# A change to a kernel

A Trainium2 kernel in raw Bass. Each change is traced through the code before it is run; then its result is given, and at the end why.

## The inputs

From the reference program:

~~~python
D_MODEL = 2048
BATCH = 1
SEQ = 512
DEPTH = 1
MIX_W = D_MODEL
POOL_W = MIX_W // 4
POOL_WINDOWS = (2, 4, 8, 16)
POOL_GROUP = POOL_W // len(POOL_WINDOWS)
GLA_W = MIX_W // 4
GLA_HEADS = 4
GLA_DV = GLA_W // GLA_HEADS
GLA_DK = GLA_DV // 2
GLA_RANK = 16
GLA_GATE_NORM = 16.0
GLA_CHUNK = 64
NSA_W = MIX_W // 2
NSA_HEAD_DIM = 64
NSA_HEADS = NSA_W // NSA_HEAD_DIM
NSA_GROUPS = 4
NSA_KV_W = NSA_GROUPS * NSA_HEAD_DIM
CMP_BLOCK = 32
CMP_STRIDE = 16
CMP_HIDDEN = 256
SLC_BLOCK = 64
N_SELECT = 16
WINDOW = 512
NSA_QBLOCK = 32
FORCE_BONUS = 100.0
FFN_HIDDEN = -(-8 * D_MODEL // (3 * 256)) * 256
EPS = 1e-6
IN_SIZES = (
    POOL_W,
    GLA_HEADS * GLA_DK,
    GLA_HEADS * GLA_DK,
    GLA_W,
    GLA_W,
    GLA_RANK,
    NSA_W,
    NSA_KV_W, NSA_KV_W,
    NSA_KV_W, NSA_KV_W,
    NSA_KV_W, NSA_KV_W,
    NSA_HEADS * 3,
)
IN_W = sum(IN_SIZES)
kernel_name = 'hybrid_pool_gla_nsa_block'
_drawn_inputs = setup_inputs
def setup_inputs(seed: int = 0) -> dict:
    key = jax.random.key(seed)
    ks = jax.random.split(key, 20)
    f32 = jnp.float32
    nrm = lambda k, shape, scale: jax.random.normal(k, shape, f32) * scale
    L, D = DEPTH, D_MODEL
    return {
        'x': nrm(ks[0], (BATCH, SEQ, D), 1.0),
        'c': nrm(ks[1], (BATCH, D), 1.0),
        'norm_mix_gain': 1.0 + nrm(ks[2], (L, D), 0.05),
        'norm_ffn_gain': 1.0 + nrm(ks[3], (L, D), 0.05),
        'w_mod': nrm(ks[4], (L, D, 6 * D), 0.5 * D ** -0.5),
        'b_mod': nrm(ks[5], (L, 6 * D), 0.02),
        'w_in': nrm(ks[6], (L, D, IN_W), D ** -0.5),
        'w_out': nrm(ks[7], (L, MIX_W, D), MIX_W ** -0.5),
        'pool_w': nrm(ks[8], (L, len(POOL_WINDOWS), POOL_GROUP, POOL_GROUP), POOL_GROUP ** -0.5),
        'pool_scale': 1.0 + nrm(ks[9], (L, POOL_W), 0.1),
        'gla_w_gk_up': nrm(ks[10], (L, GLA_RANK, GLA_HEADS * GLA_DK), GLA_RANK ** -0.5),
        'gla_b_gk': nrm(ks[11], (L, GLA_HEADS * GLA_DK), 0.02),
        'gla_norm_gain': 1.0 + nrm(ks[12], (L, GLA_DV), 0.05),
        'nsa_q_gain': 1.0 + nrm(ks[13], (L, NSA_HEAD_DIM), 0.05),
        'nsa_k_gain': 1.0 + nrm(ks[14], (L, 3, NSA_HEAD_DIM), 0.05),
        'nsa_cmp_pos': nrm(ks[15], (L, 2, CMP_BLOCK, NSA_HEAD_DIM), 0.02),
        'nsa_cmp_w1': nrm(ks[16], (L, 2, CMP_BLOCK * NSA_HEAD_DIM, CMP_HIDDEN), (CMP_BLOCK * NSA_HEAD_DIM) ** -0.5),
        'nsa_cmp_w2': nrm(ks[17], (L, 2, CMP_HIDDEN, NSA_HEAD_DIM), CMP_HIDDEN ** -0.5),
        'w_ffn_in': nrm(ks[18], (L, D, 2 * FFN_HIDDEN), D ** -0.5),
        'w_ffn_out': nrm(ks[19], (L, FFN_HIDDEN, D), FFN_HIDDEN ** -0.5),
    }
def setup_inputs(seed=0):
    import zlib
    import numpy as np
    out = dict(_drawn_inputs(seed))
    spreads = {}
    factors = {'norm_mix_gain': 4.135,
     'norm_ffn_gain': 3.877,
     'pool_scale': 4.072,
     'gla_w_gk_up': 3.573,
     'gla_b_gk': 38.889,
     'gla_norm_gain': 8.0,
     'nsa_q_gain': 8.0,
     'nsa_k_gain': 8.0,
     'nsa_cmp_pos': 34.26}
    for name, (base, spread) in spreads.items():
        noise = np.random.default_rng([zlib.crc32(name.encode()), seed]).standard_normal(out[name].shape)
        drawn = base * np.exp(spread * noise) if base else spread * noise
        out[name] = jnp.asarray(drawn.astype(out[name].dtype))
    for name, factor in factors.items():
        out[name] = (out[name] * factor).astype(out[name].dtype)
    return out
~~~

## The kernel

This version passes the check below. Parts that the changes do not touch are left out, as marked.

~~~python
from contextlib import ExitStack
import numpy as np
import concourse.bass as bass
from concourse import mybir
P = 128
D = 2048
S = 512
T = S // P
KD = D // P
U = 512
FFN = -(-8 * D // (3 * 256)) * 256
FG = FFN // (4 * P)
H, G, DH = 16, 4, 64
R = H // G
NCMP = 32
CST = 16
LH = 4
LEVELS = (64, 32, 16, 8, 4, 2, 1)
# ... lines 19 to 32 stand in the diff
ACT = mybir.ActivationFunctionType
AX = mybir.AxisListType
class Chain:
    def __init__(self, eng, sem):
        self.eng, self.sem, self.n, self.off = eng, sem, 0, 0
    def __call__(self, ins):
        self.n += 1
        ins.then_inc(self.sem, 1)
        self.eng.wait_ge(self.sem, self.off + self.n)
    def enter(self, i, per):
        self.start, self.per, self.off = self.n, per, i * per
    def leave(self, count):
        assert self.n - self.start == self.per, (self.n - self.start, self.per)
        self.n, self.off = self.start + count * self.per, 0
def layer_kernel(nc, xt, wstream, mstream, vecs, rows, tabs, cmp_tab, up, pool_w, w1, w2, out):
    with ExitStack() as ctx:
        def sem(name):
            return ctx.enter_context(nc.semaphore(name))
        place = [16512]
        def at(name, shape, dt=F32, offset=None):
            size = int(np.prod(shape[1:])) * 4
            if offset is None:
                offset = place[0]
                place[0] += -(-size // 32) * 32
            assert offset + size <= 229344, name
            return nc.alloc_sbuf_tensor_at(name, shape, dt, offset=offset)
        raw = at("raw", [P, RAW, U])
        whi = at("whi", [P, SPLIT, U], F32R)
        wlo = at("wlo", [P, SPLIT, U], F32R)
        ident = at("ident", [P, P])
        ones = at("ones", [P, P])
        vec = at("vec", [P, V_END])
        cact = at("cact", [P, KD])
        modc = at("modc", [P, 96])
        acol = at("acol", [P, KD])
        ss = at("ss", [P, 16])
        rstd = at("rstd", [P, 16])
        pbase = place[0]
        KB = 1024
        xs_base = pbase + 56 * KB
# ... lines 73 to 82 left out
        xs = at("xs", [P, 2, G, 544], F32, xs_base)
# ... lines 84 to 97 left out
        hmH = at("hmH", [P, KD, S], F32R, abase)
        hmL = at("hmL", [P, KD, S], F32R, abase + KD * S * 4)
        xT = at("xT", [P, KD, S], F32, pbase)
        xsq = at("xsq", [P, 2, S], F32, pbase + KD * S * 4)
# ... lines 102 to 108 stand in the diff
        qd[1], kd[1] = at("qd1", [P, 2, S]), at("kd1", [P, 2, S])
        gsq = at("gsq", [P, T, S], F32, pbase + 32 * KB)
        poolD = at("poolD", [P, 4, S], F32, pbase + 24 * KB)
        place[0] = pbase + 40 * KB
# ... lines 113 to 153 left out
        huL = at("huL", [P, 4, S], F32R, pbase + 4 * (KD * S + 4 * S))
        x1sq = at("x1sq", [P, 2, S], F32, tab_base)
        fvar = at("fvar", [P, S], F32, tab_base + 4 * 2 * S)
        gsil = at("gsil", [P, 2, S], F32, tab_base + 4 * 3 * S)
        hfull = at("hfull", [P, 2, S], F32, tab_base + 4 * 5 * S)
# ... lines 159 to 164 stand in the diff
        x_landed, small_landed = [sem(f"x_landed{i}") for i in range(4)], sem("small_landed")
        act_own, dve_own = sem("act_own"), sem("dve_own")
        sq_ready, sq_summed, var_ready, std_ready = sem("sq_ready"), sem("sq_summed"), sem("var_ready"), sem("std_ready")
        xn_ready = sem("xn_ready")
        cact_ready = sem("cact_ready")
        mod_used, mod_summed, hm_ready = sem("mod_used"), sem("mod_summed"), sem("hm_ready")
        mod_pe, mod_read, hm_full, hm_hi = (sem(n) for n in ("mod_pe", "mod_read", "hm_full", "hm_hi"))
        gla_const, nsa_const, dist_landed = sem("gla_const"), sem("nsa_const"), sem("dist_landed")
# ... lines 173 to 177 left out
        o_squared, o_copied, g_silu = sem("o_squared"), sem("o_copied"), sem("g_silu")
        pool_pe, pool_act = sem("pool_pe"), sem("pool_act")
        xs_shift, bd_zeroed, c_saved, c_gt, c_hid, c_hsaved, c_out, c_dve, c_act = (
            sem(n) for n in ("xs_shift", "bd_zeroed", "c_saved", "c_gt", "c_hid", "c_hsaved", "c_out", "c_dve", "c_act"))
        qk_var, qk_std, qk_norm = (sem(n) for n in ("qk_var", "qk_std", "qk_norm"))
        n_qk, n_tr, n_trs = sem("n_qk"), sem("n_tr"), sem("n_trs")
        s_psum, s_saved, p_ready, pt_psum, pt_saved, pv_done = (sem(n) for n in (
            "s_psum", "s_saved", "p_ready", "pt_psum", "pt_saved", "pv_done"))
        cs_psum, cs_ready, cp_ready, cpt_psum, cpt_saved, cpv_done, o_saved = (sem(n) for n in (
            "cs_psum", "cs_ready", "cp_ready", "cpt_psum", "cpt_saved", "cpv_done", "o_saved"))
        m_psum, m_hi, m_lo, mixed = sem("m_psum"), sem("m_hi"), sem("m_lo"), sem("mixed")
        x1_landed, x1_ready, x1_sq, x1_summed, u_ready, f_var, f_std, f_v, f_hi, f_ready = (sem(n) for n in (
            "x1_landed", "x1_ready", "x1_sq", "x1_summed", "u_ready", "f_var", "f_std", "f_v", "f_hi", "f_ready"))
        gate_done, gate_saved, up_saved, h_hi, h_lo, y_done, y_added = (sem(n) for n in (
# ... lines 192 to 198 stand in the diff
                if wait:
                    sp.wait_ge(unit_ready, 2 * j - 6)
                sp.dma_start(raw[:, 2 * slot:2 * slot + 2, :].rearrange("p a b -> p (a b)"),
                             wstream[bass.ds(j * P, P), :]).then_inc(raw_landed[slot], 16)
            def load_mod(m, slot, wait=True, shared=False):
                if wait:
                    sp.wait_ge(mod_used, m - 3)
                    if shared:
                        sp.wait_ge(mod_pe, m - 3)
                sp.dma_start(modw[:, slot, :], mstream[bass.ds(m * P, P), :]).then_inc(mod_landed[slot], 16)
            sp.dma_start(vec[:, :], vecs).then_inc(small_landed, 16)
            sp.dma_start(ident[:, :], tabs[:, 0:P]).then_inc(small_landed, 16)
            sp.dma_start(ones[:, :], tabs[:, P:2 * P]).then_inc(small_landed, 16)
# ... lines 212 to 227 stand in the diff
            with sp.Fori(0, 4) as i:
                for s in range(4):
                    load_units(4 * i + 58 + s, (s + 2) % 4)
                    load_mod(8 * i + 64 + 2 * s, 2 * s % 4)
# ... lines 232 to 258 left out
        def _(pool):
            def low_parts(first, stop):
                with pool.Fori(first, stop) as i:
                    for r in range(8):
                        s = r % SPLIT
                        pool.wait_ge(unit_hi, 8 * i + r + 1)
                        nc.gpsimd.tensor_tensor(wlo[:, s, :], raw[:, r, :], whi[:, s, :].bitcast(F32),
                                                ALU.subtract).then_inc(unit_ready, 1)
            TT = nc.gpsimd.tensor_tensor
            def low_part(u):
# ... lines 269 to 275 stand in the diff
                q_gain = row[:, R_QG:R_QG + DH].unsqueeze(1).to_broadcast([P, T * R, DH])
                TT(qn[:, :, :].rearrange("p t (r d) -> p (t r) d", d=DH),
                   q_tok[:, bass.ds(g, 1), :, :].rearrange("p g t (r d) -> p (g t r) d", d=DH), q_gain, ALU.mult)
# ... lines 279 to 296 left out
        def used(u):
            return u + SPLIT
        @block.tensor
        def _(pe):
            def passes(acc, xa, xb, wa, wb, x_stationary, first, last):
                for n, (xo, wo) in enumerate(((xa, wa), (xb, wa), (xa, wb))):
                    lhs, rhs = (xo, wo) if x_stationary else (wo, xo)
                    ins = nc.tensor.matmul(acc, lhs, rhs, start=first and n == 0, stop=last and n == 2)
                return ins
            def token_block(u0, xH, xL, nk, bank, free, after, shifted):
                for k in range(nk):
                    s = k % SPLIT
                    pe.wait_ge(unit_ready, u0 + (k + 1))
                    for t in range(T):
# ... lines 311 to 317 stand in the diff
                        if t == T - 1:
                            ins.then_inc(unit_used, 1)
# ... lines 320 to 357 stand in the diff
                                 stop=k == KD - 1).then_inc(sq_summed, 1)
            def square_pair(d):
                sum_squares(2 * d)
                sum_squares(2 * d + 1)
# ... lines 362 to 369 stand in the diff
                for j in range(4):
# ... lines 371 to 390 stand in the diff
                ins.then_inc(pe_gla, 1)
# ... lines 392 to 475 left out
            def beside(n):
                if n == 0:
                    gate_inputs()
                elif n < 5:
                    level_part(0, n - 1)
                elif 10 <= n < 38:
                    level_part(1 + (n - 10) // 4, (n - 10) % 4)
                elif n == 39:
                    decayed_keys()
                elif 40 <= n < 44:
                    linear_attention(n - 40)
                elif 48 <= n < 52:
                    pool_windows(n - 48)
                elif 52 <= n < 56:
                    pool_mix(n - 52)
                elif 66 <= n < 74:
                    compress(0, 2 * (n - 66))
                elif n == 75:
                    pe.wait_ge(c_hsaved, 1)
                    pe.wait_ge(w2_landed, 16)
                    for m in range(2):
                        ins = nc.tensor.matmul(ps[:, 6, 0:DH], hid[:, m, :], w2s[:, 0, m, :], start=m == 0, stop=m == 1)
                    ins.then_inc(c_out, 1)
                elif n == 78:
                    pe.wait_ge(c_dve, 1)
                    nc.tensor.transpose(ps[:, 7, 0:P], kcn[:, :, :].rearrange("p a b -> p (a b)"),
                                        ident[:, :]).then_inc(c_out, 1)
                elif 79 <= n < 87:
                    compress(1, 2 * (n - 79))
                elif 88 <= n < 92:
                    g = n - 88
                    pe.wait_ge(c_act, g + 1)
                    pe.wait_ge(c_dve, 2)
                    for m in range(2):
                        ins = nc.tensor.matmul(ps[:, 6 + g % 2, 0:DH], hrep[:, m, :], w2s[:, 1, m, :],
                                               start=m == 0, stop=m == 1)
                    ins.then_inc(c_out, 1)
                elif n in (100, 106, 112, 118):
                    if n == 100:
# ... lines 515 to 526 stand in the diff
            NU = len(units)
            with pe.Fori(0, G) as g:
# ... lines 529 to 673 left out
        def _(act):
            A = nc.scalar.activation
            def split(rounds, first, stop):
                for k in range(first, stop):
                    if k % 2 == 0:
                        act.wait_ge(raw_landed[k % 8 // 2], 16 * rounds + 16 * (k // 8 + 1))
                    act.wait_ge(unit_used, 8 * rounds + (k + 1))
                    A(whi[:, k % SPLIT, :], raw[:, k % 8, :], ACT.Copy).then_inc(unit_hi, 1)
            act.wait_ge(small_landed, 48)
            A(cact[:, :], vec[:, V_C:V_C + KD], ACT.Silu).then_inc(cact_ready, 1)
            for k in range(KD):
# ... lines 685 to 687 left out
                    act.wait_ge(sq_summed, k - 1)
# ... lines 689 to 733 stand in the diff
                    ins = A(q_tok[:, 2 * (i - 6):2 * (i - 5), t, :], ps[:, t, :].rearrange("p (g d) -> p g d", g=2),
                            ACT.Copy)
                ins.then_inc(proj_saved, 1)
# ... lines 737 to 745 left out
            def beside(n):
# ... lines 747 to 776 left out
                elif n == 46:
                    act.wait_ge(var_ready, 2)
                    A(rstd[:, :], ss[:, :], ACT.Sqrt).then_inc(std_ready, 1)
                elif 48 <= n < 52:
                    g = n - 48
                    act.wait_ge(pool_pe, g + 1)
                    A(poolD[:, g, :], ps[:, 4 + g, :], ACT.Copy).then_inc(pool_act, 1)
                    A(g_tok[:, g, :], g_tok[:, g, :], ACT.Silu).then_inc(g_silu, 1)
                elif 52 <= n < 56:
                    g = n - 52
                    act.wait_ge(pool_pe, 5 + g)
                    A(poolT[:, g, :], ps[:, 4 + g, :], ACT.Copy,
                      scale=vec[:, V_PSC + g:V_PSC + g + 1]).then_inc(pool_act, 1)
# ... lines 790 to 815 left out
                elif n == 102:
                    act.wait_ge(qk_var, 1)
                    A(rk[:, :, :], rk[:, :, :], ACT.Sqrt).then_inc(qk_std, 1)
                elif n == 120:
# ... lines 820 to 834 stand in the diff
            act.wait_ge(qk_var, 3)
            A(rq[:, 1, :], rq[:, 1, :], ACT.Sqrt).then_inc(qk_std, 1)
            units = [(t, r, b) for t in range(T) for r in range(R) for b in range(2)]
            with act.Fori(0, G) as g:
                act.wait_ge(kz_zeroed, 1)
                for a in range(2):
                    half = slice(a * 64, (a + 1) * 64)
# ... lines 842 to 845 left out
                for b in range(2):
                    act.wait_ge(n_tr, 4 * g + b + 3)
                    for a in range(2):
                        half = slice(a * 64, (a + 1) * 64)
# ... lines 850 to 879 left out
            for k in range(KD):
                if k < 4:
                    src = poolT[:, k, :]
                else:
                    act.wait_ge(m_psum, k - 3)
                    src = ps[:, 4 + k % 4, :]
# ... lines 886 to 950 left out
        def _(dve):
            own = Chain(dve, dve_own)
            V = nc.vector
            V.memset(rstd[:, :], 0.0).then_inc(unit_used, SPLIT)
            V.memset(macc[:, :], 0.0).then_inc(mod_read, 1)
            dve.wait_ge(mod_read, 1)
# ... lines 957 to 963 stand in the diff
                ins = V.scalar_tensor_tensor(out=macc[:, :], in0=src, scalar=scal, in1=macc[:, :],
                                             op0=ALU.mult, op1=ALU.add)
                if e == 0:
                    own(ins)
                else:
                    ins.then_inc(mod_used, 1)
                    dve.wait_ge(mod_used, 8 * q + (d + 1))
            def add_mod(q):
# ... lines 972 to 1025 stand in the diff
                                vec[:, bass.ds(V_B + 32 + 4 * (q - 8), 4)], ALU.add).then_inc(mod_read, 1)
                dve.wait_ge(mod_read, q + 2)
# ... lines 1028 to 1076 left out
            def copies(l):
                for t in range(T):
                    dve.wait_ge(lev_att, 4 * l + t + 1)
                    mask = gmask[:, l:l + 1, :].bitcast(U32).to_broadcast([P, LH, P])
                    src = ps[:, 4 + t, :].rearrange("p (h i) -> p h i", h=LH)
# ... lines 1082 to 1126 left out
            dve.wait_ge(std_ready, 2)
            own(V.reciprocal(rstd[:, :], rstd[:, :]))
            dve.wait_ge(o_copied, T)
            for t in range(T):
                o = v_tok[:, t, :].rearrange("p (h d) -> p h d", h=LH)
                own(V.tensor_tensor(o, o, rstd[:, 4 * t:4 * t + 4].unsqueeze(2).to_broadcast([P, LH, P]), ALU.mult))
                own(V.tensor_tensor(o, o, row[:, R_GLA:R_GLA + P].unsqueeze(1).to_broadcast([P, LH, P]), ALU.mult))
                dve.wait_ge(g_silu, t + 1)
# ... lines 1135 to 1144 stand in the diff
            dve.wait_ge(dve_gla, 6)
            for v in range(2):
                if v:
                    dve.wait_ge(c_hid, 1)
                for i in range(16):
                    src = xs[:, v, :, 2 * i:2 * i + 512].rearrange("p g (n s) -> p g n s", s=CST)[:, :, :, 0]
                    V.tensor_scalar(gt[:, i, :].rearrange("p (g n) -> p g n", g=G), src,
                                    vec[:, V_POS + 16 * v + i:V_POS + 16 * v + i + 1], None, ALU.add).then_inc(c_gt, 1)
# ... lines 1153 to 1340 left out
def shape_tables():
# ... lines 1342 to 1344 left out
    for w in POOL_WINDOWS:
        inside = (s_ <= t_) & (s_ > t_ - w)
        own = (s_ == t_).astype(np.float32)
# ... lines 1348 to 1359 left out
    cmp_tab = bias.reshape(T, P, H * NCMP).transpose(1, 0, 2).reshape(P, T * H * NCMP)
    return tabs, slopes, np.ascontiguousarray(cmp_tab)
def lay_out(a):
    w_in, w_out, w_f, w_y = a["w_in"][0], a["w_out"][0], a["w_ffn_in"][0], a["w_ffn_out"][0]
# ... lines 1364 to 1377 stand in the diff
    gate = [column_tile(w_f, c) for c in range(4 * FG)]
    up = [column_tile(w_f, 4 * FG + c) for c in range(4 * FG)]
    def down(g):
        return np.concatenate([column_tile(w_y[4 * P * g:4 * P * (g + 1)], d) for d in range(KD)])
# ... lines 1382 to 1388 left out
    parts.append(down(FG - 1))
# ... lines 1390 to 1404 stand in the diff
        "xt": a["x"][0].T.reshape(KD, P, S).transpose(1, 0, 2).reshape(P, KD * S), "wstream": stream, "mstream": mstream, "vecs": vecs, "rows": rows,
        "tabs": tabs, "cmp_tab": cmp_tab,
        "up": a["gla_w_gk_up"][0], "pool_w": a["pool_w"][0].transpose(1, 0, 2).reshape(P, 4 * P),
        "w1": a["nsa_cmp_w1"][0].reshape(2, KD, P, 2 * P).transpose(0, 2, 1, 3).reshape(2, P, KD * 2 * P),
# ... lines 1409 to 1421 left out
~~~

## The check

Each version is built for the chip and then run in the instruction-level simulator with its race detector on. The run must end, and the outputs must be finite and agree with the reference within bounds. A version can fail by a data race, a semaphore race, a deadlock, NaN or inf, wrong values, a read of memory that it has not written, or a refusal by the build. The simulator fills memory that was never written with NaN and refuses most reads of bytes that still belong to an earlier tile.

## Change 1, to the kernel above

~~~diff
--- before.py
+++ after.py
@@ -19,14 +19,14 @@
 POOL_WINDOWS = (2, 4, 8, 16)
 EPS = 1e-6
 FAR = 1e30
-UNITS_IN = 16 + 4 + 8 * KD
+UNITS_IN = 28 + 7 * KD + 8
 UNITS_OUT = 4 * KD
 UNITS_FFN = 2 * KD + 16
 UNITS = UNITS_IN + UNITS_OUT + FG * UNITS_FFN
 RAW = 8
 SPLIT = 4
 V_C, V_GMIX, V_GFFN, V_B, V_GKB, V_PSC, V_SLOPE, V_POS, V_END = 0, 16, 32, 48, 144, 146, 150, 166, 198
-M_SHA, M_SCA, M_GA, M_SCF, M_SHF, M_GF = 0, 16, 32, 48, 64, 80
+M_GA, M_SCF, M_SHF, M_GF = 32, 48, 64, 80
 R_QG, R_KG, R_GLA, R_END = 0, 64, 256, 384
 F32, F32R, U32 = mybir.dt.float32, mybir.dt.float32r, mybir.dt.uint32
 ALU = mybir.AluOpType
@@ -102,7 +102,10 @@
         xvar = at("xvar", [P, S], F32, pbase + (KD + 2) * S * 4)
         xrstd = at("xrstd", [P, S], F32, pbase + (KD + 3) * S * 4)
         modw = at("modw", [P, 4, 2 * U], F32, qk_base)
+        modx = at("modx", [P, 4, 2 * U], F32, xs_base)
         macc = at("macc", [P, U], F32, lg_base)
+        pacc = [at(f"pacc{i}", [P, U], F32, pbase + (40 + 2 * i) * KB) for i in range(2)]
+        pacc2 = [at(f"pacc2{i}", [P, U // 2], F32, pbase + (44 + i) * KB) for i in range(2)]
         place[0] = pbase + 24 * KB
         qd, kd = [None, None], [None, None]
         qd[0], kd[0] = at("qd0", [P, 2, S]), at("kd0", [P, 2, S])
@@ -159,6 +162,8 @@
         ps = ctx.enter_context(nc.psum_tensor("ps", [P, 8, U], F32))
         raw_landed = [sem(f"raw_landed{i}") for i in range(4)]
         mod_landed = [sem(f"mod_landed{i}") for i in range(4)]
+        pre_landed = [sem(f"pre_landed{i}") for i in range(8)]
+        mod_scaled, mod_pool, mod_sums, kc_saved = (sem(n) for n in ("mod_scaled", "mod_pool", "mod_sums", "kc_saved"))
         unit_hi, unit_ready, unit_used = sem("unit_hi"), sem("unit_ready"), sem("unit_used")
         dve_steps = sem("dve_steps")
         tile_done, proj_saved = sem("tile_done"), sem("proj_saved")
@@ -192,7 +197,16 @@
             "gate_done", "gate_saved", "up_saved", "h_hi", "h_lo", "y_done", "y_added"))
         stored, kz_zeroed = sem("stored"), sem("kz_zeroed")
         block = ctx.enter_context(nc.Block())
-        U_LG, U_N, U_OUT, U_FFN = 16, 20, UNITS_IN, UNITS_IN + UNITS_OUT
+        U_N, U_OUT, U_FFN = 28, UNITS_IN, UNITS_IN + UNITS_OUT
+        def block_units(i):
+            return 8 if i == 3 else KD
+        def block_start(i):
+            return U_N + KD * i - (8 if i > 3 else 0)
+        def tiles_before(i):
+            return 4 + 3 * i - (2 if i > 3 else 0)
+        UNIT_STEPS = (4, 6, 7, 9, 10, 12, 13)
+        def pre_tile(m):
+            return modw[:, m % 8, :] if m % 8 < 4 else modx[:, m % 8 - 4, :]
         @block.sync
         def _(sp):
             def load_units(j, slot, wait=True):
@@ -212,16 +226,25 @@
             for n in range(4):
                 sp.dma_start(xT[:, 4 * n:4 * n + 4, :].rearrange("p a b -> p (a b)"),
                              xt[:, 4 * n * S:(4 * n + 4) * S]).then_inc(x_landed[n], 16)
-            for m in range(4):
-                load_mod(m, m, wait=False)
+            def load_pre(m):
+                if m >= 8:
+                    sp.wait_ge(mod_used, m - 7)
+                    sp.wait_ge(mod_pe, m - 7)
+                    sp.wait_ge(mod_pool, m - 7)
+                sp.dma_start(pre_tile(m), mstream[m * P:(m + 1) * P, :]).then_inc(pre_landed[m % 8], 16)
+            for m in range(8):
+                load_pre(m)
             for j in range(4):
                 load_units(j, j, wait=False)
-            with sp.Fori(1, 16) as i:
+            for m in range(8, 64):
+                load_pre(m)
+                if m in (20, 24, 34, 38, 41, 44, 47, 50, 53, 57, 61):
+                    j = 4 + (20, 24, 34, 38, 41, 44, 47, 50, 53, 57, 61).index(m)
+                    load_units(j, j % 4)
+            load_units(15, 3)
+            with sp.Fori(0, 10) as i:
                 for s in range(4):
-                    load_mod(4 * i + s, s, shared=True)
-            with sp.Fori(0, 13) as i:
-                for s in range(4):
-                    load_units(4 * i + 4 + s, s)
+                    load_units(4 * i + 16 + s, s)
             load_units(56, 0)
             load_units(57, 1)
             sp.wait_ge(c_hid, 2)
@@ -269,7 +292,27 @@
                 pool.wait_ge(unit_hi, u + 1)
                 TT(wlo[:, u % SPLIT, :], raw[:, u % 8, :], whi[:, u % SPLIT, :].bitcast(F32),
                    ALU.subtract).then_inc(unit_ready, 1)
-            low_parts(0, U_OUT // 8)
+            def add_scaled(m):
+                q, d = m // 8, m % 8
+                if d == 0 and q >= 2:
+                    pool.wait_ge(mod_sums, q - 1)
+                pool.wait_ge(mod_scaled, m + 1)
+                src = pre_tile(m)[:, U // 2:U]
+                if d == 0:
+                    ins = nc.gpsimd.tensor_copy(pacc2[q % 2][:, :], src)
+                else:
+                    pool.wait_ge(mod_pool, m)
+                    ins = TT(pacc2[q % 2][:, :], pacc2[q % 2][:, :], src, ALU.add)
+                ins.then_inc(mod_pool, 1)
+            for u in range(4):
+                low_part(u)
+            for m in range(64):
+                add_scaled(m)
+                if m >= 16 and (m % 16) in UNIT_STEPS:
+                    low_part(4 + 7 * (m // 16 - 1) + UNIT_STEPS.index(m % 16))
+            for u in range(25, 32):
+                low_part(u)
+            low_parts(4, U_OUT // 8)
             for u in range(U_OUT // 8 * 8, U_OUT):
                 low_part(u)
             def gains(g):
@@ -311,7 +354,7 @@
                         if k == 0:
                             pe.wait_ge(*free(t))
                             if shifted:
-                                pe.wait_ge(xs_shift, t + 1)
+                                pe.wait_ge(xs_shift, 3 + min(t, 1))
                         tok = slice(t * P, (t + 1) * P)
                         ins = passes(ps[:, bank + t, :], xH[:, k, tok], xL[:, k, tok], whi[:, s, :], wlo[:, s, :],
                                      True, k == 0, k == nk - 1)
@@ -320,38 +363,46 @@
                         elif k == nk - 1:
                             ins.then_inc(tile_done, 1)
                     after(k)
-            def column_block(u0, xH, xL, free, x_ready, bank, after=None):
-                for k in range(KD):
-                    s = k % SPLIT
-                    pe.wait_ge(unit_ready, u0 + (k + 1))
-                    pe.wait_ge(*x_ready(k))
-                    for c in range(4):
-                        if k == 0:
-                            pe.wait_ge(*free(c))
-                        col = slice(c * P, (c + 1) * P)
-                        ins = passes(ps[:, bank + c, :], xH[:, k, :], xL[:, k, :], whi[:, s, col], wlo[:, s, col],
-                                     False, k == 0, k == KD - 1)
-                        if c == 3:
-                            ins.then_inc(unit_used, 1)
-                        elif k == KD - 1:
-                            ins.then_inc(tile_done, 1)
-                    if after is not None:
-                        after(k)
+            def value_block(u0, after):
+                for j in range(8):
+                    s = j % SPLIT
+                    pe.wait_ge(unit_ready, u0 + (j + 1))
+                    for kk in range(2):
+                        k = 2 * j + kk
+                        for c in range(2):
+                            if k == 0:
+                                pe.wait_ge(proj_saved, 12 + c + 1)
+                            col = slice((2 * kk + c) * P, (2 * kk + c + 1) * P)
+                            ins = passes(ps[:, c, :], hmH[:, k, :], hmL[:, k, :], whi[:, s, col], wlo[:, s, col],
+                                         False, k == 0, k == KD - 1)
+                            if k == KD - 1 and c == 0:
+                                ins.then_inc(tile_done, 1)
+                    ins.then_inc(unit_used, 1)
+                    after(2 * j)
+                    after(2 * j + 1)
             def modulate(q, beside=None):
-                pe.wait_ge(mod_read, q + 1)
+                acc = ps[:, 7, 4 * (q % 2):4 * (q % 2) + 4]
+                if q:
+                    pe.wait_ge(mod_read, q + 1)
                 for d in range(8):
-                    pe.wait_ge(mod_landed[d % 4], 32 * q + 16 * (d // 4 + 1))
+                    m = 8 * q + d
+                    pe.wait_ge(pre_landed[m % 8], 16 * (m // 8 + 1))
                     for j in range(2):
-                        ins = nc.tensor.matmul(ps[:, 4 + j, 0:1], modw[:, d % 4, j * P:(j + 1) * P],
-                                               cact[:, 2 * d:2 * d + 1], start=d == 0, stop=False)
+                        ins = nc.tensor.matmul(acc[:, j:j + 1], pre_tile(m)[:, j * P:(j + 1) * P],
+                                               cact[:, 2 * d:2 * d + 1], start=d == 0 and j == 0, stop=False,
+                                               skip_group_check=True)
                     ins.then_inc(mod_pe, 1)
                     if beside is not None:
                         beside(d)
                 pe.wait_ge(mod_used, 8 * q + 8)
                 for j in range(4):
-                    ins = nc.tensor.matmul(ps[:, 4 + j, 0:1], macc[:, j * P:(j + 1) * P], ones[:, 0:1],
-                                           start=j >= 2, stop=True)
-                ins.then_inc(mod_summed, 1)
+                    nc.tensor.matmul(acc[:, j:j + 1], pacc[q % 2][:, j * P:(j + 1) * P], ones[:, 0:1], start=False,
+                                     stop=j < 2, skip_group_check=True)
+                pe.wait_ge(mod_pool, 8 * q + 8)
+                for j in range(2):
+                    ins = nc.tensor.matmul(acc[:, 2 + j:3 + j], pacc2[q % 2][:, j * P:(j + 1) * P], ones[:, 0:1],
+                                           start=False, stop=True, skip_group_check=True)
+                ins.then_inc(mod_sums, 1)
             def sum_squares(k):
                 pe.wait_ge(sq_ready, k + 1)
                 nc.tensor.matmul(ps[:, 0, :], ones[:, :], xsq[:, k % 2, :], start=k == 0,
@@ -362,8 +413,44 @@
             pe.wait_ge(small_landed, 48)
             pe.wait_ge(cact_ready, 1)
             modulate(0, square_pair)
-            with pe.Fori(1, 8) as i:
-                modulate(i)
+            def first_unit(u):
+                kq, i, s = u // 7, u % 7, u % SPLIT
+                pe.wait_ge(unit_ready, u + 1)
+                if u == 0:
+                    pe.wait_ge(var_ready, 1)
+                if i < 4:
+                    k = 4 * kq + i
+                    pe.wait_ge(hm_ready, k + 1)
+                    for c in range(4):
+                        col = slice(c * P, (c + 1) * P)
+                        ins = passes(ps[:, c, :], hmH[:, k, :], hmL[:, k, :], whi[:, s, col], wlo[:, s, col],
+                                     False, k == 0, k == KD - 1)
+                        if k == KD - 1 and c < 3:
+                            ins.then_inc(tile_done, 1)
+                elif i == 4:
+                    for k in range(4 * kq, 4 * kq + 4):
+                        col = slice((k % 4) * 64, (k % 4) * 64 + 64)
+                        ins = passes(ps[0:64, 4, :], hmH[:, k, :], hmL[:, k, :], whi[:, s, col], wlo[:, s, col],
+                                     False, k == 0, k == KD - 1)
+                else:
+                    for kk in range(2):
+                        k = 4 * kq + 2 * (i - 5) + kk
+                        for c in range(2):
+                            col = slice((2 * kk + c) * P, (2 * kk + c + 1) * P)
+                            ins = passes(ps[:, 5 + c, :], hmH[:, k, :], hmL[:, k, :], whi[:, s, col], wlo[:, s, col],
+                                         False, k == 0, k == KD - 1)
+                            if k == KD - 1 and c == 0:
+                                ins.then_inc(tile_done, 1)
+                ins.then_inc(unit_used, 1)
+            modulate(1)
+            for kq in range(1, 4):
+                for half in range(2):
+                    def at_step(d):
+                        if 8 * half + d in UNIT_STEPS:
+                            first_unit(7 * (kq - 1) + UNIT_STEPS.index(8 * half + d))
+                    modulate(2 * kq + half, at_step)
+            for u in range(21, 28):
+                first_unit(u)
             def sum_columns(q, bank):
                 pe.wait_ge(mod_used, 8 * q + 8)
                 pe.wait_ge(mod_read, q + 1)
@@ -371,20 +458,13 @@
                     ins = nc.tensor.matmul(ps[:, bank, j:j + 1], macc[:, j * P:(j + 1) * P], ones[:, 0:1],
                                            start=True, stop=True)
                 ins.then_inc(mod_summed, 1)
-            pe.wait_ge(mod_read, 9)
-            column_block(0, hmH, hmL, lambda c: (var_ready, 1), lambda k: (hm_ready, k + 1), 0)
-            for k in range(KD):
-                if k % 4 == 0:
-                    pe.wait_ge(unit_ready, U_LG + k // 4 + 1)
-                col = slice((k % 4) * 64, (k % 4) * 64 + 64)
-                ins = passes(ps[0:64, 4, :], hmH[:, k, :], hmL[:, k, :], whi[:, k // 4, col], wlo[:, k // 4, col],
-                             False, k == 0, k == KD - 1)
-                if k % 4 == 3:
-                    ins.then_inc(unit_used, 1)
             def gate_inputs():
                 pe.wait_ge(gla_const, 16 * 5)
                 pe.wait_ge(act_gla, 1)
                 pe.wait_ge(proj_saved, 4)
+                pe.wait_ge(kc_saved, 2)
+                pe.wait_ge(xs_shift, 2)
+                pe.wait_ge(mod_read, 9)
                 for f in range(2):
                     ins = nc.tensor.matmul(ps[:, 4 + f, :], upw[0:16, f * P:(f + 1) * P], lgT[0:16, :], start=True,
                                            stop=True)
@@ -515,12 +595,10 @@
                         pe.wait_ge(c_saved, 1)
                     sum_columns(8 + (n - 100) // 6, 7)
             for i in range(8):
-                u0 = U_N + KD * i
                 if i == 3:
-                    column_block(u0, hmH, hmL, lambda c: (proj_saved, 4 * i + c + 1), lambda k: (hm_ready, KD), 0,
-                                 after=lambda k: beside(KD * i + k))
+                    value_block(block_start(3), lambda k: beside(KD * 3 + k))
                 else:
-                    token_block(u0, hmH, hmL, KD, 0, lambda t: (proj_saved, 4 * i + t + 1),
+                    token_block(block_start(i), hmH, hmL, KD, 0, lambda t: (proj_saved, 20 if i == 4 and t else 4 * i + t + 1),
                                 after=lambda k: beside(KD * i + k), shifted=i == 4)
             pe.wait_ge(c_saved, 1)
             units = [(t, r, b) for t in range(T) for r in range(R) for b in range(2)]
@@ -689,45 +767,65 @@
                 A(xsq[:, k % 2, :], xT[:, k, :], ACT.Square).then_inc(sq_ready, 1)
             act.wait_ge(var_ready, 1)
             A(xrstd[:, :], xvar[:, :], ACT.Sqrt).then_inc(std_ready, 1)
+            def scale_rows(m):
+                act.wait_ge(pre_landed[m % 8], 16 * (m // 8 + 1))
+                part = pre_tile(m)[:, U // 2:U]
+                A(part, part, ACT.Copy, scale=cact[:, 2 * (m % 8):2 * (m % 8) + 1]).then_inc(mod_scaled, 1)
+            def hm_high(k):
+                act.wait_ge(hm_full, k + 1)
+                A(hmH[:, k, :], xT[:, k, :], ACT.Copy).then_inc(hm_hi, 1)
+            act.wait_ge(cact_ready, 1)
+            split(0, 0, 4)
+            for m in range(64):
+                scale_rows(m)
+                if m >= 16 and 2 <= m % 16 < 6:
+                    hm_high(4 * (m // 16 - 1) + m % 16 - 2)
+                if m >= 16 and (m % 16) in UNIT_STEPS:
+                    u = 4 + 7 * (m // 16 - 1) + UNIT_STEPS.index(m % 16)
+                    split(0, u, u + 1)
+            for k in range(12, 16):
+                hm_high(k)
             for dst, src in ((ptab[:, :, :].rearrange("p a b -> p (a b)"), tabs[:, 2 * P:14 * P]),
                              (gmask[:, :, :].rearrange("p a b -> p (a b)"), tabs[:, 14 * P:22 * P]),
                              (row[:, :], rows.partition_broadcast(P)),
                              (poolw[:, :], pool_w), (upw[0:16, :], up)):
                 act.dma_start(dst, src).then_inc(gla_const, 16)
-            split(0, 0, 4)
-            for k in range(KD):
-                act.wait_ge(hm_full, k + 1)
-                A(hmH[:, k, :], xT[:, k, :], ACT.Copy).then_inc(hm_hi, 1)
-                if k >= 4:
-                    split(0, k, k + 1)
-            act.wait_ge(hm_ready, KD)
-            split(0, 16, 19)
+            split(0, 25, 29)
             for c in range(4):
                 if c < 3:
                     act.wait_ge(tile_done, c + 1)
                 else:
-                    act.wait_ge(unit_used, used(16))
+                    act.wait_ge(unit_used, used(25))
                 A(qkT[:, c, :], ps[:, c, :], ACT.Copy, scale=DH ** -0.5 if c < 2 else 1.0).then_inc(proj_saved, 1)
-                if c == 2:
-                    split(0, 19, 20)
-            split(0, 20, 24)
-            act.wait_ge(unit_used, used(20))
+            split(0, 29, 30)
+            act.wait_ge(unit_used, used(26))
             A(lgT[0:64, :], ps[0:64, 4, :], ACT.Copy).then_inc(act_gla, 1)
+            split(0, 30, 31)
+            for c in range(2):
+                if c == 0:
+                    act.wait_ge(tile_done, 4)
+                else:
+                    act.wait_ge(unit_used, used(28))
+                for a in range(2):
+                    ins = A(xs[0:64, 0, 2 * c + a, 0:S], ps[a * 64:(a + 1) * 64, 5 + c, :], ACT.Copy)
+                ins.then_inc(kc_saved, 1)
+            split(0, 31, 32)
             def high(u):
                 if u % 2 == 0:
                     act.wait_ge(raw_landed[u % 8 // 2], 16 * (u // 8 + 1))
                 act.wait_ge(unit_used, u + 1)
                 A(whi[:, u % SPLIT, :], raw[:, u % 8, :], ACT.Copy).then_inc(unit_hi, 1)
             def save_tile(i, t):
-                if t < 3:
-                    act.wait_ge(tile_done, 3 * i + 3 + t + 1)
+                if t < (1 if i == 3 else 3):
+                    act.wait_ge(tile_done, tiles_before(i) + t + 1)
                 else:
-                    act.wait_ge(unit_used, used(U_N + KD * (i + 1)))
+                    act.wait_ge(unit_used, used(block_start(i + 1)))
                 if i == 3:
                     for a in range(2):
-                        g = 2 * (t % 2) + a
-                        ins = A(xs[0:64, t // 2, g, 0:S], ps[a * 64:(a + 1) * 64, t, :], ACT.Copy)
-                elif i < 6:
+                        ins = A(xs[0:64, 1, 2 * t + a, 0:S], ps[a * 64:(a + 1) * 64, t, :], ACT.Copy)
+                    ins.then_inc(proj_saved, 2)
+                    return
+                if i < 6:
                     dst = (u_tok, v_tok, g_tok, None, kv_tok[0], kv_tok[1])[i]
                     ins = A(dst[:, t, :], ps[:, t, :], ACT.Copy)
                 else:
@@ -820,15 +918,20 @@
                     act.wait_ge(qk_var, 2)
                     A(rq[:, 0, :], rq[:, 0, :], ACT.Sqrt).then_inc(qk_std, 1)
             for i in range(8):
-                for k in range(KD):
-                    u = U_N + KD * i + k
-                    if k == KD - 1:
-                        for t in range(3):
+                last = block_units(i) - 1
+                for k in range(last + 1):
+                    u = block_start(i) + k
+                    if k == last:
+                        for t in range(1 if i == 3 else 3):
                             save_tile(i, t)
                     high(u + 4)
-                    if k == KD - 1:
-                        save_tile(i, 3)
-                    beside(KD * i + k)
+                    if k == last:
+                        save_tile(i, 1 if i == 3 else 3)
+                    if i == 3:
+                        beside(KD * i + 2 * k)
+                        beside(KD * i + 2 * k + 1)
+                    else:
+                        beside(KD * i + k)
             o = 2 * P
             act.dma_start(dist[:, :], tabs[:, o + 20 * P:o + 24 * P]).then_inc(dist_landed, 16)
             act.dma_start(cmpb[:, :, :].rearrange("p a b -> p (a b)"), cmp_tab).then_inc(nsa_const, 16)
@@ -957,7 +1060,7 @@
             def mod_step(q, d, e):
                 src, scal = modw[:, d % 4, e * U:(e + 1) * U], cact[:, 2 * d + e:2 * d + e + 1]
                 if e == 0:
-                    dve.wait_ge(mod_landed[d % 4], 32 * q + 16 * (d // 4 + 1))
+                    dve.wait_ge(mod_landed[d % 4], 32 * (q - 8) + 16 * (d // 4 + 1))
                 if d == 0 and e == 0:
                     own(V.tensor_scalar(macc[:, :], src, scal, None, ALU.mult))
                     return
@@ -972,54 +1075,65 @@
                 for d in range(8):
                     mod_step(q, d, 0)
                     mod_step(q, d, 1)
-            def half_mod(i):
+            def pre_mod(q, inside=None):
+                acc = pacc[q % 2]
+                if q >= 2:
+                    dve.wait_ge(mod_sums, q - 1)
                 for d in range(8):
-                    dve.wait_ge(mod_landed[d % 4], 32 * i + 16 * (d // 4 + 1))
-                    src, scal = modw[:, d % 4, U:2 * U], cact[:, 2 * d + 1:2 * d + 2]
+                    m = 8 * q + d
+                    dve.wait_ge(pre_landed[m % 8], 16 * (m // 8 + 1))
+                    src, scal = pre_tile(m)[:, U:2 * U], cact[:, 2 * d + 1:2 * d + 2]
                     if d == 0:
-                        own(V.tensor_scalar(macc[:, :], src, scal, None, ALU.mult))
+                        ins = V.tensor_scalar(acc[:, :], src, scal, None, ALU.mult)
                     else:
-                        own(V.scalar_tensor_tensor(out=macc[:, :], in0=src, scalar=scal, in1=macc[:, :],
-                                                   op0=ALU.mult, op1=ALU.add))
-                    V.scalar_tensor_tensor(out=macc[:, U // 2:U], in0=modw[:, d % 4, U // 2:U],
-                                           scalar=cact[:, 2 * d:2 * d + 1], in1=macc[:, U // 2:U],
-                                           op0=ALU.mult, op1=ALU.add).then_inc(mod_used, 1)
-                    dve.wait_ge(mod_used, 8 * i + (d + 1))
-                dve.wait_ge(mod_summed, i + 1)
-                V.tensor_tensor(modc[:, bass.ds(4 * i, 4)], ps[:, 4:8, 0], vec[:, bass.ds(V_B + 4 * i, 4)],
-                                ALU.add).then_inc(mod_read, 1)
+                        ins = V.scalar_tensor_tensor(out=acc[:, :], in0=src, scalar=scal, in1=acc[:, :],
+                                                     op0=ALU.mult, op1=ALU.add)
+                    ins.then_inc(mod_used, 1)
+                    dve.wait_ge(mod_used, m + 1)
+                    if d == 1 and inside is not None:
+                        inside()
+            def pre_columns(q):
+                dve.wait_ge(mod_sums, q + 1)
+                V.tensor_tensor(modc[:, 4 * q:4 * q + 4], ps[:, 7, 4 * (q % 2):4 * (q % 2) + 4],
+                                vec[:, V_B + 4 * q:V_B + 4 * q + 4], ALU.add).then_inc(mod_read, 1)
+                dve.wait_ge(mod_read, q + 2)
+            def modulate_rows(kq):
+                own(V.scalar_tensor_tensor(out=acol[:, 4 * kq:4 * kq + 4], in0=modc[:, 8 * kq + 4:8 * kq + 8], scalar=1.0,
+                                           in1=vec[:, V_GMIX + 4 * kq:V_GMIX + 4 * kq + 4], op0=ALU.add, op1=ALU.mult))
+                dve.wait_ge(xn_ready, 4 * kq + 4)
+                for k in range(4 * kq, 4 * kq + 6):
+                    if k < 4 * kq + 4:
+                        V.tensor_scalar(xT[:, k, :], xT[:, k, :], acol[:, k:k + 1], modc[:, 8 * kq + k % 4:8 * kq + k % 4 + 1],
+                                        ALU.mult, ALU.add).then_inc(hm_full, 1)
+                    if k >= 4 * kq + 2:
+                        dve.wait_ge(hm_hi, k - 1)
+                        V.tensor_tensor(hmL[:, k - 2, :], xT[:, k - 2, :], hmH[:, k - 2, :].bitcast(F32),
+                                        ALU.subtract).then_inc(hm_ready, 1)
+            def normalise_rows(kq):
+                dve.wait_ge(std_ready, 1)
+                for k in range(4 * kq, 4 * kq + 4):
+                    V.tensor_tensor(xT[:, k, :], xT[:, k, :], xrstd[:, :], ALU.mult).then_inc(xn_ready, 1)
             dve.wait_ge(cact_ready, 1)
-            with dve.Fori(0, 2) as i:
-                own.enter(i, 8)
-                half_mod(i)
-            own.leave(2)
+            pre_mod(0)
             dve.wait_ge(sq_summed, KD)
             own(V.tensor_scalar(xvar[:, :], ps[:, 0, :], 1.0 / D, EPS, ALU.mult, ALU.add))
             V.reciprocal(xvar[:, :], xvar[:, :]).then_inc(var_ready, 1)
-            with dve.Fori(0, 4) as i:
-                own.enter(i, 8)
-                half_mod(i + 2)
-                dve.wait_ge(std_ready, 1)
-                for k in range(4):
-                    x_k = xT[:, bass.ds(4 * i + k, 1), :].rearrange("p a b -> p (a b)")
-                    V.tensor_tensor(x_k, x_k, xrstd[:, :], ALU.mult).then_inc(xn_ready, 1)
-            own.leave(4)
-            with dve.Fori(0, 2) as i:
-                own.enter(i, 8)
-                half_mod(i + 6)
-            own.leave(2)
-            dve.wait_ge(mod_read, 9)
-            own(V.scalar_tensor_tensor(out=acol[:, :], in0=modc[:, 16:32], scalar=1.0, in1=vec[:, V_GMIX:V_GMIX + 16],
-                                       op0=ALU.add, op1=ALU.mult))
-            dve.wait_ge(xn_ready, KD)
-            for k in range(KD + 1):
-                if k < KD:
-                    V.tensor_scalar(xT[:, k, :], xT[:, k, :], acol[:, k:k + 1], modc[:, k:k + 1],
-                                    ALU.mult, ALU.add).then_inc(hm_full, 1)
-                if k:
-                    dve.wait_ge(hm_hi, k)
-                    V.tensor_tensor(hmL[:, k - 1, :], xT[:, k - 1, :], hmH[:, k - 1, :].bitcast(F32),
-                                    ALU.subtract).then_inc(hm_ready, 1)
+            pre_mod(1, lambda: pre_columns(0))
+            normalise_rows(0)
+            for kq in range(1, 4):
+                def last_rows():
+                    pre_columns(2 * kq - 1)
+                    modulate_rows(kq - 1)
+                pre_mod(2 * kq, last_rows)
+                normalise_rows(kq)
+                pre_mod(2 * kq + 1, lambda: pre_columns(2 * kq))
+            pre_columns(7)
+            modulate_rows(3)
+            for c in range(2):
+                dve.wait_ge(kc_saved, c + 1)
+                for a in range(2):
+                    ins = V.tensor_copy(xs[64:128, 0, 2 * c + a, 0:S - 1], ps[a * 64:(a + 1) * 64, 5 + c, 1:S])
+                ins.then_inc(xs_shift, 1)
             def finish_mod(q, bank):
                 dve.wait_ge(mod_summed, q + 1)
                 V.tensor_tensor(modc[:, bass.ds(32 + 4 * (q - 8), 4)], ps[:, bank, 0:4],
@@ -1135,10 +1249,10 @@
                 V.tensor_tensor(v_tok[:, t, :], v_tok[:, t, :], g_tok[:, t, :], ALU.mult).then_inc(dve_gla, 1)
             dve.wait_ge(pool_act, 8)
             V.memset(bd[:, :, :], 0.0).then_inc(bd_zeroed, 1)
-            for c in range(4):
-                dve.wait_ge(proj_saved, 17 + c)
+            for c in range(2):
+                dve.wait_ge(proj_saved, 18 + 2 * c)
                 for a in range(2):
-                    ins = V.tensor_copy(xs[64:128, c // 2, 2 * (c % 2) + a, 0:S - 1], ps[a * 64:(a + 1) * 64, c, 1:S])
+                    ins = V.tensor_copy(xs[64:128, 1, 2 * c + a, 0:S - 1], ps[a * 64:(a + 1) * 64, c, 1:S])
                 ins.then_inc(xs_shift, 1)
             dve.wait_ge(xs_shift, 4)
             dve.wait_ge(proj_saved, 20)
@@ -1364,14 +1478,20 @@
     units = np.zeros((UNITS, P, U), np.float32)
     def k_tiles(w):
         return w.reshape(-1, P, w.shape[1])
-    units[0:16] = k_tiles(w_in[:, 512:1024])
+    qk, kc, vc = (k_tiles(w_in[:, c:c + n]) for c, n in ((512, U), (3088, 256), (3344, 256)))
     narrow = k_tiles(np.concatenate([w_in[:, 2048:2064], w_in[:, 4624:4672]], axis=1))
-    for k in range(KD):
-        units[16 + k // 4, :, (k % 4) * 64:(k % 4) * 64 + 64] = narrow[k]
-    n = 20
-    for c in (0, 1024, 1536, 3088, 3600, 4112, 2064, 2576):
-        units[n:n + KD] = k_tiles(w_in[:, c:c + U])
-        n += KD
+    def pairs(tiles):
+        return tiles.reshape(-1, 2, P, U // 2).transpose(0, 2, 1, 3).reshape(-1, P, U)
+    for kq in range(4):
+        units[7 * kq:7 * kq + 4] = qk[4 * kq:4 * kq + 4]
+        for k in range(4):
+            units[7 * kq + 4, :, k * 64:(k + 1) * 64] = narrow[4 * kq + k]
+        units[7 * kq + 5:7 * kq + 7] = pairs(kc[4 * kq:4 * kq + 4])
+    n = 28
+    for c in (0, 1024, 1536, None, 3600, 4112, 2064, 2576):
+        part = pairs(vc) if c is None else k_tiles(w_in[:, c:c + U])
+        units[n:n + len(part)] = part
+        n += len(part)
     def column_tile(w, c):
         tile = w[:, c * P:(c + 1) * P]
         return tile.reshape(-1, 4, P, P).transpose(0, 2, 1, 3).reshape(-1, P, U)
@@ -1390,15 +1510,18 @@
     units[n:] = np.concatenate(parts)
     stream = units.reshape(UNITS // 2, 2, P, U).transpose(0, 2, 1, 3).reshape(UNITS // 2 * P, 2 * U)
     order = (0, 1, 2, 4, 3, 5)
-    w_mod = a["w_mod"][0].reshape(8, 2, P, 6, 4, U)[:, :, :, order]
-    mstream = w_mod.transpose(3, 4, 0, 2, 1, 5).reshape(24 * 8 * P, 2 * U)
-    b_mod = a["b_mod"][0].reshape(6, D)
+    def quarters(m):
+        m = m[list(order)].reshape(24, *m.shape[2:])
+        return np.concatenate([m[[0, 4, 1, 5, 2, 6, 3, 7]], m[8:]])
+    w_mod = a["w_mod"][0].reshape(8, 2, P, 6, 4, U).transpose(3, 4, 0, 2, 1, 5)
+    mstream = quarters(w_mod).reshape(24 * 8 * P, 2 * U)
+    b_mod = quarters(a["b_mod"][0].reshape(6, 4, U)).reshape(24 * U)
     def cols(v):
         return v.reshape(-1, P).T
     tabs, slopes, cmp_tab = shape_tables()
     pos = a["nsa_cmp_pos"][0].reshape(2, 16, P).transpose(2, 0, 1).reshape(P, 32)
     vecs = np.concatenate([cols(a["c"][0]), cols(a["norm_mix_gain"][0]), cols(a["norm_ffn_gain"][0]),
-                           *[cols(b_mod[i]) for i in order], cols(a["gla_b_gk"][0]),
+                           cols(b_mod), cols(a["gla_b_gk"][0]),
                            cols(a["pool_scale"][0]), np.broadcast_to(slopes, (P, H)), pos], axis=1)
     rows = np.concatenate([a["nsa_q_gain"][0], a["nsa_k_gain"][0].reshape(-1), a["gla_norm_gain"][0]])
     return {
~~~

### Trace

1. Hunks in order.
- Constants: `UNITS_IN = 28 + 7 * KD + 8` = 148; `M_SHA`, `M_SCA` dropped.
- Buffers: `modx` at `xs_base`, `pacc` and `pacc2` at `pbase` + 40 to 46 KiB.
- Semaphores: `pre_landed[8]`, `mod_scaled`, `mod_pool`, `mod_sums`, `kc_saved`.
- SP: 64 modulation tiles go through 8 slots, with unit loads woven in.
- Pool: `add_scaled` sums into `pacc2`; low parts are reordered.
- PE: `value_block`, a new `modulate` in bank 7, `first_unit` in banks 0 to 6; `gate_inputs` gains three waits.
- ACT: `scale_rows`, `hm_high`, key copies into `xs`, a new block 3.
- DVE: `pre_mod`, `pre_columns`, `modulate_rows`, `normalise_rows` replace `half_mod`; `mod_step` waits on `32 * (q - 8)`; two `xs` shift loops.
- Host: unit order, `quarters`.

2. Space. `xT` takes 32 KiB, `xsq` 4, `xvar` 2 and `xrstd` 2, so they end at `pbase` + 40 KiB. `pacc` fills 40 to 44 and `pacc2` 44 to 46. `modx` is 16 KiB from 56. Other tensors are placed from 40 KiB by left-out lines. The ACT DMAs of `ptab`, `gmask` and `row` now follow `hm_high(15)`, which waits for `hm_full` 16, which follows `pre_columns(7)` and its `mod_sums` 8. Every `pacc` reader has finished by then.

3. Can a slot of `pre_tile` be overwritten early? `load_pre(8)` waits for `mod_used`, `mod_pe` and `mod_pool` at 1; m=36 waits for 29; m=63 waits for 56. Pool's increment follows `mod_scaled`, so ACT is covered too. ACT rewrites columns 256:512, PE reads 0:256 and DVE reads 512:1024 of the tile, so the three are disjoint. `pre_landed[m % 8]` reaches 16*(m//8+1) on trip m, and the next load of the slot starts only after its consumers. These waits close the slots.

4. Are `pacc` and `pacc2` reused too soon? For q=2 DVE and Pool wait for `mod_sums` 1, which comes after `modulate(0)`; for q=7 they wait for 6. The two buffers alternate, so the order holds.

5. Bank 7. PE writes columns 4*(q%2) onward while `pre_columns(q)` reads the same bank. `modulate(1)` waits for `mod_read` 2, which `pre_columns(0)` supplies on top of the initial memset's 1. `modulate(7)` waits for 8, from `pre_columns(6)`. Only d=0, j=0 has start, and the Trainium skill's page "PSUM — Partial Sum Buffer" says that flag clears the written bits over the bank for the quadrants written. Columns 1, 2 and 3 are then first written over clear bits and overwrite, and later writes add. The cleared other half has already been read. The sums come out right.

6. Does the start of the kernel lock up? `modulate(0)` issues `square_pair(d)` at each d, so `sq_summed` reaches 16 without Pool. DVE finishes `pre_mod(0)` and raises `var_ready`; ACT then runs `split(0, 0, 4)` and `scale_rows(0..7)`, Pool follows, and PE's `mod_pool` 8 is met. DVE reaches m=9 in `pre_mod(1)` and calls `pre_columns(0)`, which frees `modulate(1)`. The start runs on.

7. A middle trip, m=57. ACT `split(0, 21, 22)` needs `unit_used` 22, which is 4 from the memset plus PE's `first_unit(17)`. PE runs that in `modulate(7)` at d=1, m=57, and k=11 needs `hm_ready` 12. DVE gives that in `modulate_rows(2)` inside `pre_mod(6)` at m=49, with ACT's `hm_high(8..11)` at m=50 to 53. The raw pair j=10 was loaded after m=47. SP's j=14 at m=61 waits for `unit_ready` 22, met by Pool at m=57. No cycle appears.

8. Unit counts. The woven list loads j=4 to 14, then 15, then 16 to 55. ACT converts 0-3, 4-24, 25-31, then `high(u+4)` starts at 32. Pool does 0-3, 4-24, 25-31, then `low_parts(4, 18)` from 32 to 143 and the last four to 147. The orders agree.

9. Key columns. Banks 5 and 6 are copied by ACT, then shifted by DVE after `kc_saved`. `gate_inputs` waits for `kc_saved` 2 and `xs_shift` 2 before it writes banks 4 and 5. Block 3 makes `proj_saved` 18 then 20; DVE waits for 18 and 20, and block 4 waits for `xs_shift` 3 then 4. These match. `modx` is dead before ACT writes `xs`, because `tile_done` 4 follows the last modulation on PE.

10. The removed increments. The old `modulate` ended with `ins.then_inc(mod_summed, 1)`, eight times in all; the new one ends with `ins.then_inc(mod_sums, 1)`. The old `half_mod` waited for `mod_summed` at i + 1, which confirms those eight as the base count. Which waits on `mod_summed` remain? `finish_mod` keeps `dve.wait_ge(mod_summed, q + 1)` with q from 8, since its destination is `32 + 4 * (q - 8)`. For q=8 that demands 9. The printed incrementer left is `sum_columns`, one per call, and its first call is `sum_columns(8, 7)` at n=100, giving 1.

11. Could later calls of `sum_columns` raise it to 9? At n=106 `sum_columns(9, 7)` runs `pe.wait_ge(mod_used, 8 * q + 8)`, that is 80, and then `pe.wait_ge(mod_read, q + 1)`, that is 10, ahead of its matmuls. `mod_read` stands at 1 + 8 = 9 after `pre_columns(7)`, and the tenth comes from `finish_mod(8)` itself. So PE cannot get past these waits, `mod_read` 10 among them, while DVE waits for `mod_summed` 9. The hunk rebased `mod_landed` by `(q - 8)` and left this wait unshifted. The call sites of `finish_mod` are left out, but q=8 must precede any `mod_read` of 10. Any unseen increment is unchanged, and the passing version already counted its eight from `modulate`; the loss of eight stands.

12. Host order. `quarters` interleaves groups 0, 4, 1, 5 and so on; `modulate_rows(kq)` reads shifts at 8kq to 8kq+3 and scales at 8kq+4 to 8kq+7. Bias uses the same function. The values agree.

13. Weighing. The slots, accumulators, bank 7 and early chains all close on printed waits, and no race shows before n=100. The missing eight counts on `mod_summed` stop DVE in `finish_mod(8)` and PE at n=106 on every schedule. The forecast is a deadlock.

Verdict before the run: it deadlocks (chance of passing: 4 in 100).

### Result

The version failed with a data race.

~~~text
RaceCondition: Single-core race (core 0)
READ(g_tok_63) without proper synchronization with prior op WRITE(g_tok_63) which is Activation instruction #223, but this READ is only synchronized with Activation instructions through #222.
Prior Instruction I-7770 : ACT Activation wait:S[tile_done]>=13 out=[dt.float32@g_tok_63_set+1024:[[2048, 128], [1, 512]]] in=[dt.float32@ps_set+1024:[[4096, 128], [1, 512]], 0, 1, 0] func=ActivationFunctionType.Copy  update:S[proj_saved]++1
Current Instruction I-7788 : ACT Activation out=[dt.float32@g_tok_63_set+1024:[[2048, 128], [1, 512]]] in=[dt.float32@g_tok_63_set+1024:[[2048, 128], [1, 512]], 0, 1, 0] func=ActivationFunctionType.Silu  update:S[g_silu]++1
~~~

## Trying a fix

The READ is the `Silu` at n == 50 on `g_tok[:, 2, :]`; the WRITE, #223, is `save_tile(2, 2)`, whose `tile_done` wait is 4 + 6 + 2 + 1 = 13. It makes `proj_saved` 15. The `Silu` waits only for `pool_pe` 3. The removed `column_block` made PE wait for `proj_saved` 13 to 16 before `pool_windows`; `value_block` stops at `12 + c + 1` = 14, covering #222. n == 51 has the same gap with the sixteenth save. PE must again wait for 16 before `beside(48)`; this also restores the order for left-out readers. Separately, steps 10 and 11 hold: `modulate` no longer supplies eight counts of `mod_summed`. Keeping `mod_summed` there restores the base that `finish_mod`, and any left-out wait, expects.

~~~diff
--- before.py
+++ after.py
@@ -164,5 +164,5 @@
         mod_landed = [sem(f"mod_landed{i}") for i in range(4)]
         pre_landed = [sem(f"pre_landed{i}") for i in range(8)]
-        mod_scaled, mod_pool, mod_sums, kc_saved = (sem(n) for n in ("mod_scaled", "mod_pool", "mod_sums", "kc_saved"))
+        mod_scaled, mod_pool, kc_saved = (sem(n) for n in ("mod_scaled", "mod_pool", "kc_saved"))
         unit_hi, unit_ready, unit_used = sem("unit_hi"), sem("unit_ready"), sem("unit_used")
         dve_steps = sem("dve_steps")
@@ -296,5 +296,5 @@
                 q, d = m // 8, m % 8
                 if d == 0 and q >= 2:
-                    pool.wait_ge(mod_sums, q - 1)
+                    pool.wait_ge(mod_summed, q - 1)
                 pool.wait_ge(mod_scaled, m + 1)
                 src = pre_tile(m)[:, U // 2:U]
@@ -372,5 +372,5 @@
                         for c in range(2):
                             if k == 0:
-                                pe.wait_ge(proj_saved, 12 + c + 1)
+                                pe.wait_ge(proj_saved, 12 + 2 * (c + 1))
                             col = slice((2 * kk + c) * P, (2 * kk + c + 1) * P)
                             ins = passes(ps[:, c, :], hmH[:, k, :], hmL[:, k, :], whi[:, s, col], wlo[:, s, col],
@@ -403,5 +403,5 @@
                     ins = nc.tensor.matmul(acc[:, 2 + j:3 + j], pacc2[q % 2][:, j * P:(j + 1) * P], ones[:, 0:1],
                                            start=False, stop=True, skip_group_check=True)
-                ins.then_inc(mod_sums, 1)
+                ins.then_inc(mod_summed, 1)
             def sum_squares(k):
                 pe.wait_ge(sq_ready, k + 1)
@@ -1079,5 +1079,5 @@
                 acc = pacc[q % 2]
                 if q >= 2:
-                    dve.wait_ge(mod_sums, q - 1)
+                    dve.wait_ge(mod_summed, q - 1)
                 for d in range(8):
                     m = 8 * q + d
@@ -1094,5 +1094,5 @@
                         inside()
             def pre_columns(q):
-                dve.wait_ge(mod_sums, q + 1)
+                dve.wait_ge(mod_summed, q + 1)
                 V.tensor_tensor(modc[:, 4 * q:4 * q + 4], ps[:, 7, 4 * (q % 2):4 * (q % 2) + 4],
                                 vec[:, V_B + 4 * q:V_B + 4 * q + 4], ALU.add).then_inc(mod_read, 1)
~~~

PE waits for `proj_saved` 14 and 16 before `pool_windows(0)`, so each `pool_pe` count carries all four saves of block 2. ACT makes those saves without needing any unit of block 3, so no cycle arises. `mod_summed` reaches 8 before `sum_columns(8, 7)` and 9 after it, which `finish_mod(8)` asks for. Later increments come from PE in order. The remaining risk is a further fault in the stretch past n == 50, which the race hid. Chance of passing: 80 in 100.

The patched version passed the check.

The pass confirms that the race is gone; it proves neither half of the patch alone, and the patched version was not run on a chip. It cures both faults but adds order: banks 0 and 1 need `proj_saved` 13 and 14, and PE now waits for 14 and 16, so the block also waits for saves 15 and 16, which its own banks do not need. "PE must again wait for 16" is false: `act.wait_ge(proj_saved, 13 + g)` before the Silu would order this read. Whether a left-out reader needs PE's wait cannot be seen in the printed lines.

## Why change 1 failed

The rule, from the message, is that issue order on ACT does not order its read after its own earlier write. Before the change, PE's four waits passed that order back through `unit_used` in `high(u + 4)` and through `pool_pe`.

Chip harm is unclear. The Trainium skill's VectorE page reports stale same-engine reads between consecutive operations, cured on DVE by one intervening operation; here several ACT operations intervene.

The trace in hindsight. No step visited the Silu at n = 48 to 51. Step 9 checked block 3 for its `xs` copies and `proj_saved` totals, and did not list the waits removed with `column_block`. Two waits are enough for banks 0 and 1, the banks that `value_block` writes; the question left unasked was who else relied on 15 and 16. The chain is printed except for the body of `pool_windows`. Step 13's claim that no race shows before n=100 was false.

Steps 10 and 11 recount correctly: 8 lost increments, 9 demanded, `mod_read` at 9 against 10. That deadlock lies at n = 100 and later, after the race, so no run met it; the call sites of `finish_mod` are left out. The patched version gives the eight counts back by ending `modulate` in `ins.then_inc(mod_summed, 1)`.

To carry over. When a rewrite drops waits, list each dropped wait value and find every later access, on any engine, the one that raised the value included, that was ordered after the counted work only through the dropped wait.
